# A change to a kernel

A Trainium2 kernel in Tile. Each change is traced through the code before it is run; then its result is given, and at the end why.

## The inputs

From the reference program:

~~~python
D_MODEL = 1024
BATCH = 1
SEQ = 4096
DEPTH = 1
ATTN_WIDTH = D_MODEL // 2
HGRN_WIDTH = D_MODEL - ATTN_WIDTH
MIX_WIDTH = ATTN_WIDTH + HGRN_WIDTH
ATTN_HEAD_DIM = 64
ATTN_HEADS = ATTN_WIDTH // ATTN_HEAD_DIM
HGRN_EXPAND = 128
HGRN_HEADS = HGRN_WIDTH // HGRN_EXPAND
DILATED_PATTERNS = ((128, 1), (512, 4), (2048, 16))
ATTN_BLOCK = 128
ROPE_THETA = 500000.0
ROPE_DIMS = ATTN_HEAD_DIM // 4
HGRN_CHUNK = 64
NORM_EPS = 1e-6
IN_COLS = 4 * ATTN_WIDTH + 4 * HGRN_WIDTH
kernel_name = "hymba_dilated_attn_hgrn2_hybrid"
_first_inputs = setup_inputs
_narrow_inputs = setup_inputs
_drawn_inputs = setup_inputs
def setup_inputs(seed: int = 0) -> dict:
    key = jax.random.key(seed)
    ks = jax.random.split(key, 10)
    x = jax.random.normal(ks[0], (BATCH, SEQ, D_MODEL), jnp.float32)
    offset = jax.random.randint(ks[1], (BATCH, 1), 0, 4096, dtype=jnp.int32)
    positions = (offset + jnp.arange(SEQ, dtype=jnp.int32)[None, :]).astype(jnp.int32)
    w_in = jax.random.normal(ks[2], (DEPTH, D_MODEL, IN_COLS), jnp.float32) * D_MODEL ** -0.5
    w_out = jax.random.normal(ks[3], (DEPTH, MIX_WIDTH, D_MODEL), jnp.float32) * MIX_WIDTH ** -0.5
    mix_norm_w = 1.0 + 0.02 * jax.random.normal(ks[4], (DEPTH, D_MODEL), jnp.float32)
    attn_out_norm_w = 1.0 + 0.02 * jax.random.normal(ks[5], (DEPTH, ATTN_WIDTH), jnp.float32)
    hgrn_out_norm_w = 1.0 + 0.02 * jax.random.normal(ks[6], (DEPTH, HGRN_WIDTH), jnp.float32)
    hgrn_lb_raw = 0.1 * jax.random.normal(ks[7], (DEPTH + 1, HGRN_WIDTH), jnp.float32)
    final_norm_w = 1.0 + 0.02 * jax.random.normal(ks[8], (D_MODEL,), jnp.float32)
    return {"x": x, "positions": positions, "w_in": w_in, "w_out": w_out,
            "mix_norm_w": mix_norm_w, "attn_out_norm_w": attn_out_norm_w,
            "hgrn_out_norm_w": hgrn_out_norm_w, "hgrn_lb_raw": hgrn_lb_raw,
            "final_norm_w": final_norm_w}
def setup_inputs(seed=0):
    import zlib
    import numpy as np
    out = dict(_first_inputs(seed))
    spreads = {}
    factors = {}
    for name, (base, spread) in spreads.items():
        noise = np.random.default_rng([zlib.crc32(name.encode()), seed]).standard_normal(out[name].shape)
        drawn = base * np.exp(spread * noise) if base else spread * noise
        out[name] = __import__('jax').numpy.asarray(drawn.astype(out[name].dtype))
    for name, factor in factors.items():
        out[name] = (out[name] * factor).astype(out[name].dtype)
    return out
def setup_inputs(seed=0):
    out = dict(_narrow_inputs(seed))
    wider = {'mix_norm_w': 3.6,
     'attn_out_norm_w': 8.65,
     'hgrn_out_norm_w': 8.59,
     'hgrn_lb_raw': 12.0,
     'final_norm_w': 3.37}
    for name, times in wider.items():
        mean = out[name].mean()
        out[name] = (mean + times * (out[name] - mean)).astype(out[name].dtype)
    return out
def setup_inputs(seed=0):
    import zlib
    import numpy as np
    out = dict(_drawn_inputs(seed))
    spreads = {}
    factors = {}
    for name, (base, spread) in spreads.items():
        noise = np.random.default_rng([zlib.crc32(name.encode()), seed]).standard_normal(out[name].shape)
        drawn = base * np.exp(spread * noise) if base else spread * noise
        out[name] = __import__('jax').numpy.asarray(drawn.astype(out[name].dtype))
    for name, factor in factors.items():
        out[name] = (out[name] * factor).astype(out[name].dtype)
    return out
~~~

## The kernel

This version passes the check below.

~~~python
from contextlib import ExitStack
import numpy as np
import concourse.bacc as bacc
import concourse.bass as bass
import concourse.tile as tile
from concourse import mybir
from concourse._compat import with_exitstack
from concourse.bass_utils import run_bass_kernel_spmd
F32 = mybir.dt.float32
F32R = mybir.dt.float32r
I32 = mybir.dt.int32
U8 = mybir.dt.uint8
AF = mybir.ActivationFunctionType
ALU = mybir.AluOpType
AX = mybir.AxisListType
PSUM = bass.MemoryType.PSUM
DRAM = bass.MemoryType.DRAM
S = 4096
D = 1024
NB = 32
KT = 8
NH = 8
EPS = 1e-6
NEG = -1e30
TWO_PI = 6.283185307179586
C1 = 6.28125
C2 = float(np.float32(1.9353071795e-03))
C3 = TWO_PI - C1 - C2
MAGIC = 12582912.0
BIG = 1.0e19
ORDER = ["A0", "A1", "A2", "A3", "H0", "H1", "H2", "H3"]
def cols(t, r, d, j, n, p=slice(None)):
    a = r + d * 128 * j
    return t[p, a : a + d * (128 * n - 1) + 1 : d]
@with_exitstack
def layer(ctx: ExitStack, tc: tile.TileContext, x, xT, xP, pos, w_in, w_out, nw, anw, hnw, lbraw, fnw,
          ident_in, mask_in, trih_in, invf_in, out):
    nc = tc.nc
    V, A, G, T = nc.vector, nc.scalar, nc.gpsimd, nc.tensor
    dma = nc.sync.dma_start
    const = ctx.enter_context(tc.tile_pool(name="const", bufs=1))
    dram = ctx.enter_context(tc.tile_pool(name="scratch", bufs=1, space=DRAM))
    ps_p = ctx.enter_context(tc.tile_pool(name="ps_p", bufs=2, space=PSUM))
    ps_t = ctx.enter_context(tc.tile_pool(name="ps_t", bufs=3, space=PSUM))
    ps_o = ctx.enter_context(tc.tile_pool(name="ps_o", bufs=1, space=PSUM))
    ps_h = ctx.enter_context(tc.tile_pool(name="ps_h", bufs=1, space=PSUM))
    qk_d = [dram.tile([128, 4, S], F32, name=f"qk_d{p}") for p in range(4)]
    v_d = [dram.tile([S, 2, 128], F32, name=f"v_d{p}") for p in range(4)]
    sg_d = dram.tile([S, 512], F32, name="sg_d")
    y_d = dram.tile([S, D], F32, name="y_d")
    ml_d = dram.tile([NH, 2, 2, S], F32, name="ml_d")
    omlb_d = dram.tile([1, 512], F32, name="omlb_d")
    rstd_d = dram.tile([1, S], F32, name="rstd_d")
    ident = const.tile([128, 128], F32, name="ident")
    mask = const.tile([128, 256], F32, name="mask")
    trih = const.tile([128, 128], F32, name="trih")
    caus = const.tile([128, 128], U8, name="caus")
    nwt = const.tile([128, KT], F32, name="nwt")
    nnwt = const.tile([128, KT], F32, name="nnwt")
    mid = ExitStack()
    wp = mid.enter_context(tc.tile_pool(name="wp", bufs=8))
    xp = mid.enter_context(tc.tile_pool(name="xp", bufs=2))
    one = ExitStack()
    p1p = one.enter_context(tc.tile_pool(name="p1p", bufs=4))
    rcos = const.tile([128, NB, 8], F32, name="rcos")
    rsin = const.tile([128, NB, 8], F32, name="rsin")
    ssq = const.tile([128, NB], F32, name="ssq")
    rstd = const.tile([128, NB], F32, name="rstd")
    nrstd = const.tile([128, NB], F32, name="nrstd")
    dma(nwt, nw)
    V.tensor_scalar(nnwt, nwt, -1.0, None, op0=ALU.mult)
    def rotary_tables():
        su = p1p
        pt = su.tile([128, NB], I32, name="pt", bufs=1)
        pf = su.tile([128, NB], F32, name="pf", bufs=1)
        inv = su.tile([128, 8], F32, name="inv", bufs=1)
        dma(pt, pos)
        dma(inv, invf_in)
        V.tensor_copy(pf, pt)
        ang = su.tile([128, NB, 8], F32, name="ang", bufs=1)
        kk = su.tile([128, NB, 8], F32, name="kk", bufs=1)
        wrap = su.tile([128, NB, 8], F32, name="wrap", bufs=1)
        G.tensor_tensor(ang, pf.unsqueeze(2).to_broadcast([128, NB, 8]), inv.unsqueeze(1).to_broadcast([128, NB, 8]),
                        op=ALU.mult)
        G.tensor_scalar(kk, ang, 1.0 / TWO_PI, MAGIC, op0=ALU.mult, op1=ALU.add)
        G.tensor_scalar(kk, kk, MAGIC, None, op0=ALU.subtract)
        for c in (C1, C2, C3):
            V.scalar_tensor_tensor(ang, kk, -c, ang, op0=ALU.mult, op1=ALU.add)
        lim = 3.1415925
        G.tensor_scalar(kk, ang, TWO_PI / 4, None, op0=ALU.add)
        G.tensor_scalar(wrap, kk, TWO_PI / 2, -TWO_PI, op0=ALU.is_gt, op1=ALU.mult)
        G.tensor_tensor(kk, kk, wrap, op=ALU.add)
        for t in (ang, kk):
            G.tensor_scalar(t, t, lim, -lim, op0=ALU.min, op1=ALU.max)
        A.activation(rsin, ang, AF.Sin)
        A.activation(rcos, kk, AF.Sin)
    def constants():
        for t, src in ((ident, ident_in), (mask, mask_in), (trih, trih_in)):
            dma(t, src)
        V.tensor_scalar(caus, trih, 0.0, None, op0=ALU.is_gt)
    def lower_bounds():
        lb = p1p.tile([4, 2, 128], F32, name="lb", bufs=1)
        mx = p1p.tile([4, 128], F32, name="lbm", bufs=1)
        dma(lb, lbraw.rearrange("t (h e) -> h t e", h=4))
        V.tensor_max(mx, lb[:, 0], lb[:, 1])
        for t in range(2):
            V.tensor_sub(lb[:, t], lb[:, t], mx)
        A.activation(lb, lb, AF.Exp)
        V.tensor_add(mx, lb[:, 0], lb[:, 1])
        V.reciprocal(mx, mx)
        V.tensor_mul(mx, mx, lb[:, 1])
        dma(omlb_d.rearrange("o (h e) -> (o h) e", h=4), mx)
    def rsqrt(pool, u, n, scale, eps, tag):
        m = pool.tile([128, n], F32, name=tag + "m")
        V.tensor_scalar(m, u, scale, eps, op0=ALU.mult, op1=ALU.add)
        r = pool.tile([128, n], F32, name=tag + "r")
        A.activation(r, m, AF.Ln)
        A.activation(r, r, AF.Exp, scale=-0.5)
        q = pool.tile([128, n], F32, name=tag + "q")
        V.tensor_mul(q, r, r)
        V.tensor_mul(q, q, m)
        V.tensor_scalar(q, q, -0.5, 1.5, op0=ALU.mult, op1=ALU.add)
        V.tensor_mul(r, r, q)
        return r
    def after(i, j):
        tc.add_manual_dep(i.ins, j.ins.name, mybir.DependencyInfo(mybir.DependencyClass.NoSync, mybir.DependencyReason.DATA),
                          reason="order of accumulation groups in a bank")
    def fetch_w(g, k, rp, tag, bufs):
        raw = rp.tile([128, 512], F32, name=tag, bufs=bufs)
        dma(raw, w_in[g, k])
        return raw
    def load_w(g, wp, n, rp, tag, bufs, raws=()):
        for k in range(KT):
            raw = raws[k] if k < len(raws) else fetch_w(g, k, rp, tag, bufs)
            hi = wp.tile([128, 512], F32R, name="whi", bufs=n)
            lo = wp.tile([128, 512], F32R, name="wlo", bufs=n)
            if ORDER[g][0] == "H":
                parts = ((slice(0, 128), nnwt), (slice(128, 512), nwt))
            else:
                parts = ((slice(0, 512), nwt),)
            for c, s in parts:
                if False:
                    V.tensor_scalar(hi[:, c], raw[:, c], s[:, k : k + 1], None, op0=ALU.mult)
                else:
                    A.activation(hi[:, c], raw[:, c], AF.Copy, scale=s[:, k : k + 1])
                V.scalar_tensor_tensor(lo[:, c], raw[:, c], s[:, k : k + 1], hi[:, c].bitcast(F32),
                                       op0=ALU.mult, op1=ALU.subtract)
            yield hi, lo
    def load_x(b, lo_eng):
        res = []
        with tc.high_priority():
            for h in range(2):
                raw = xp.tile([128, 512], F32, name="raw", bufs=3)
                dma(raw, xT[b, :, h * 512 : (h + 1) * 512])
                hi = xp.tile([128, 512], F32R, name="xhi", bufs=4)
                lo = xp.tile([128, 512], F32R, name="xlo", bufs=4)
                A.activation(hi, raw, AF.Copy)
                lo_eng.tensor_tensor(lo, raw, hi.bitcast(F32), op=ALU.subtract)
                res.append((hi, lo))
        return res
    def project(X, W):
        ps = ps_p.tile([128, 512], F32, name="proj")
        for k in range(KT):
            hi, lo = X[k // 4]
            c = slice((k % 4) * 128, (k % 4 + 1) * 128)
            whi, wlo = W[k]
            T.matmul(ps, hi[:, c], whi, start=(k == 0), stop=False)
            T.matmul(ps, hi[:, c], wlo, start=False, stop=False)
            T.matmul(ps, lo[:, c], whi, start=False, stop=(k == KT - 1))
        return ps
    def load_pair(t):
        res = []
        with tc.high_priority():
            for q in range(4):
                raw = xp.tile([128, 512], F32, name="raw", bufs=3)
                dma(raw, xP[t, :, q * 512 : (q + 1) * 512])
                hi = xp.tile([128, 512], F32R, name="xhi", bufs=4)
                lo = xp.tile([128, 512], F32R, name="xlo", bufs=4)
                A.activation(hi, raw, AF.Copy)
                G.tensor_tensor(lo, raw, hi.bitcast(F32), op=ALU.subtract)
                res.append((hi, lo))
        return res
    def accumulate(groups):
        first = None
        for k in range(KT):
            for g, (o, pairs) in enumerate(groups):
                for n, (l, r) in enumerate(pairs(k)):
                    m = T.matmul(o, l, r, start=first is None, stop=(k == KT - 1 and g == len(groups) - 1 and n == 2))
                    if first is None:
                        first = m
                    elif k == 0 and n == 0:
                        after(m, first)
    def project_T(X, W):
        ps = ps_p.tile([128, 512], F32, name="proj")
        def pairs(c):
            def f(k):
                xs = slice(k % 2 * 256, k % 2 * 256 + 256)
                (xh, xl), (wh, wl) = X[k // 2], W[k]
                return (wh[:, c], xh[:, xs]), (wh[:, c], xl[:, xs]), (wl[:, c], xh[:, xs])
            return f
        accumulate([(ps[:, 256 * n : 256 * (n + 1)], pairs(slice(128 * n, 128 * (n + 1)))) for n in range(2)])
        return ps
    def project_N(X, W):
        ps = ps_p.tile([128, 512], F32, name="proj")
        def pairs(n):
            def f(k):
                a = k % 2 * 256 + n * 128
                xs, c = slice(a, a + 128), slice(256, 512)
                (xh, xl), (wh, wl) = X[k // 2], W[k]
                return (xh[:, xs], wh[:, c]), (xh[:, xs], wl[:, c]), (xl[:, xs], wh[:, c])
            return f
        accumulate([(ps[:, 256 * n : 256 * (n + 1)], pairs(n)) for n in range(2)])
        return ps
    def row_sums(b):
        s2 = p1p.tile([128, 2], F32, name="s2")
        for h in range(2):
            xr = xp.tile([128, 512], F32, name="raw", bufs=3)
            dma(xr, x[b * 128 : (b + 1) * 128, h * 512 : (h + 1) * 512])
            A.activation(xr, xr, AF.Square, accum_out=s2[:, h : h + 1])
        V.tensor_add(ssq[:, b : b + 1], s2[:, 0:1], s2[:, 1:2])
    def row_stats(b):
        r = rsqrt(p1p, ssq[:, b : b + 1], 1, 1.0 / D, EPS, "rs")
        V.tensor_copy(rstd[:, b : b + 1], r)
        V.tensor_scalar(nrstd[:, b : b + 1], r, -1.0, None, op0=ALU.mult)
    def sigm(e):
        V.tensor_scalar(e, e, BIG, 1.0, op0=ALU.min, op1=ALU.add)
        A.activation(e, e, AF.Ln)
        A.activation(e, e, AF.Exp, scale=-1.0)
    def attn_rows(pool, p, b, ps, gv, pt_):
        bs = slice(b * 128, (b + 1) * 128)
        rt = pool.tile([128, 512], F32, name="rt")
        A.activation(rt, ps, AF.Copy, scale=rstd[:, b : b + 1])
        t2 = pool.tile([128, 4, 16], F32, name="rot")
        c = rt[:, 0:256].rearrange("p (q e) -> p q e", q=4)
        sn = rsin[:, b : b + 1, :].to_broadcast([128, 4, 8])
        V.scalar_tensor_tensor(t2[:, :, 0:8], c[:, :, 8:16], -1.0, sn, op0=ALU.mult, op1=ALU.mult)
        V.tensor_mul(t2[:, :, 8:16], c[:, :, 0:8], sn)
        c4 = c[:, :, 0:16].rearrange("p q (h e) -> p q h e", h=2)
        V.tensor_mul(c4, c4, rcos[:, b : b + 1, :].unsqueeze(1).to_broadcast([128, 4, 2, 8]))
        V.tensor_add(c[:, :, 0:16], c[:, :, 0:16], t2)
        hl = pool.tile([128, 2, 128], F32R, name="hl")
        rv = rt[:, 256:384].rearrange("p (q e) -> p q e", q=2)
        V.tensor_copy(hl[:, :, 0:64], rv)
        G.tensor_tensor(hl[:, :, 64:128], rv, hl[:, :, 0:64].bitcast(F32), op=ALU.subtract)
        dma(v_d[p][bs], hl.bitcast(F32))
        for q in range(2):
            T.transpose(pt_[:, q * 128 : (q + 1) * 128], rt[:, q * 128 : (q + 1) * 128], ident)
        st = pool.tile([128, 4, 128], F32R, name="stk")
        sf = st.rearrange("p n c -> p (n c)")
        A.activation(sf[:, 0:256], pt_, AF.Copy)
        V.tensor_sub(sf[:, 256:512], pt_, sf[:, 0:256].bitcast(F32))
        dma(qk_d[p][:, :, bs], st.bitcast(F32))
        e = pool.tile([128, 128], F32, name="sg")
        A.activation(e, rt[:, 384:512], AF.Exp, scale=-1.0)
        sigm(e)
        V.tensor_mul(e, e, rt[:, 384:512])
        V.tensor_mul(e, e, gv)
        dma(sg_d[bs, p * 128 : (p + 1) * 128], e)
    hst = {}
    def load_vec(pool, name):
        p = int(name[1])
        c = slice(p * 128, (p + 1) * 128)
        v0 = pool.tile([128, 128], F32, name="gv0" + name[0], bufs=3 if name[0] == "A" else 2)
        dma(v0, (anw if name[0] == "A" else hnw)[:, c].partition_broadcast(128))
        if name[0] == "A":
            return v0
        v1 = pool.tile([128, 2], F32, name="gv1", bufs=2)
        dma(v1[:, 0:1], omlb_d[:, c].rearrange("o c -> c o"))
        V.tensor_scalar(v1[:, 1:2], v1[:, 0:1], -1.0, None, op0=ALU.mult)
        return v0, v1
    def hgrn_gates(t, ps):
        omlb, nomlb = hvec[1][:, 0:1], hvec[1][:, 1:2]
        rb = hp.tile([128, 256], F32, name="hrb", bufs=2)
        dma(rb, rstd_d[:, t * 256 : (t + 1) * 256].partition_broadcast(128))
        z = hp.tile([128, 2, 256], F32, name="hz", bufs=1)
        e = hp.tile([128, 2, 256], F32, name="he", bufs=1)
        V.tensor_tensor(z, ps.rearrange("p (a c) -> p a c", a=2), rb.unsqueeze(1).to_broadcast([128, 2, 256]), op=ALU.mult)
        A.activation(e, z, AF.Exp, scale=-1.0)
        sigm(e)
        G.tensor_tensor(z[:, 1], z[:, 1], e[:, 1], op=ALU.mult)
        cum = hp.tile([128, 256], F32, name="hcum", bufs=1)
        A.activation(cum, e[:, 0], AF.Ln, scale=nomlb, bias=1.0)
        V.tensor_tensor_scan(cum, keep, cum, 0.0, op0=ALU.mult, op1=ALU.add)
        half = hp.tile([128, 2], F32, name="hhalf", bufs=1)
        V.tensor_scalar(half, cum[:, 127:256:128], 0.5, None, op0=ALU.mult)
        for n in range(2):
            c = slice(128 * n, 128 * (n + 1))
            V.tensor_scalar(cum[:, c], cum[:, c], half[:, n : n + 1], None, op0=ALU.subtract)
        ea = hp.tile([128, 256], F32, name="hea", bufs=2)
        A.activation(ea, cum, AF.Exp)
        A.activation(cum, cum, AF.Exp, scale=-1.0)
        qd = hp.tile([128, 256], F32, name="hqd", bufs=2)
        G.tensor_tensor(qd, z[:, 1], ea, op=ALU.mult)
        kd = hp.tile([128, 256], F32, name="hkd", bufs=2)
        V.scalar_tensor_tensor(kd, e[:, 0], omlb, cum, op0=ALU.mult, op1=ALU.mult)
        return qd, kd, ea
    def hgrn_values(t, ps):
        n0 = 2 * t % 4
        if n0 == 0:
            hst["gv"] = hp.tile([128, 4, 256], F32, name="hgv", bufs=2)
            hst["ss"] = hp.tile([128, 4], F32, name="hss", bufs=2)
        gv = hst["gv"][:, n0 : n0 + 2]
        for n in range(2):
            b = 2 * t + n
            A.activation(gv[:, n], ps[:, 256 * n : 256 * (n + 1)], AF.Copy, scale=rstd[:, b : b + 1])
        e = hp.tile([128, 2, 128], F32, name="heg", bufs=1)
        A.activation(e, gv[:, :, 0:128], AF.Exp, scale=-1.0)
        sigm(e)
        G.tensor_tensor(gv[:, :, 0:128], gv[:, :, 0:128], e, op=ALU.mult)
        G.tensor_tensor(gv[:, :, 0:128], gv[:, :, 0:128], hvec[0].unsqueeze(1).to_broadcast([128, 2, 128]), op=ALU.mult)
    def hgrn_block(hh, b, qd, kd, g):
        st = hst
        vo = st["gv"][:, b % 4, 128:256]
        p = ps_h.tile([128, 512], F32, name=f"hp{b % 2 + 1}")
        T.matmul(p[0:64, 0:128], kd[:, 0:64], qd, start=True, stop=True)
        T.matmul(p[64:128, 64:128], kd[:, 64:128], qd[:, 64:128], start=True, stop=True)
        T.transpose(p[:, 384:512], kd, ident)
        k = hp.tile([128, 128], F32, name="hk", bufs=2)
        A.activation(k, p[:, 384:512], AF.Copy)
        att = atts[b % 2]
        V.copy_predicated(att[0:64, :], caus[0:64, :], p[0:64, 0:128])
        V.copy_predicated(att[64:128, 64:128], caus[64:128, 64:128], p[64:128, 64:128])
        kv = T.matmul(p[:, 128:256], k, vo, start=True, stop=True)
        po = p[:, 256:384]
        o1 = T.matmul(po, att, vo, start=True, stop=(b == 0))
        after(o1, kv)
        if b > 0:
            sp = hp.tile([128, 128], F32, name="hs", bufs=2)
            V.tensor_scalar(sp, st["R"], st["g"], g, op0=ALU.mult, op1=ALU.mult)
            T.matmul(po, qd, sp, start=False, stop=True)
        R = hp.tile([128, 128], F32, name="hR", bufs=2)
        if b > 0:
            V.tensor_add(R, p[:, 128:256], sp)
        else:
            V.tensor_copy(R, p[:, 128:256])
        st["R"], st["g"] = R, g
        A.activation(vo, po, AF.Copy)
        sq = hp.tile([128, 128], F32, name="hsq", bufs=1)
        A.activation(sq, vo, AF.Square, accum_out=st["ss"][:, b % 4 : b % 4 + 1])
        if b % 4 == 3:
            r = rsqrt(hp, st["ss"], 4, 1.0 / 128, EPS, "hr")
            gv = st["gv"]
            for i in range(4):
                V.scalar_tensor_tensor(gv[:, i, 128:256], gv[:, i, 128:256], r[:, i : i + 1], gv[:, i, 0:128],
                                       op0=ALU.mult, op1=ALU.mult)
            b0 = b - 3
            dma(y_d[b0 * 128 : (b0 + 4) * 128, 512 + hh * 128 : 512 + (hh + 1) * 128].rearrange("(i p) c -> p i c", p=128),
                gv[:, :, 128:256])
    def load_qk(h, c0, n):
        cs = slice(c0, c0 + n)
        qk = qk_d[h // 2][64 * (h % 2) : 64 * (h % 2) + 64]
        for t, u0, u1 in ((K1, 1, 3), (Q1, 0, 0), (Q2, 2, 2)):
            dma(t[0:64, cs].bitcast(F32), qk[:, u0, cs])
            dma(t[64:128, cs].bitcast(F32), qk[:, u1, cs])
    def score(h, d, r, j0, ml, loc):
        ps = ps_t.tile([128, 512], F32, name="att")
        pt = tp.tile([128, 512], F32, name="pt", bufs=5)
        off = 0
        parts = []
        for j in (j0, j0 + 1):
            nk = 2 if j else 1
            o = ps[:, off : off + 128 * nk]
            ks = (r, d, j - nk + 1, nk)
            T.matmul(o, cols(Q1, r, d, j, 1), cols(K1, *ks), start=True, stop=False)
            T.matmul(o, cols(Q2, r, d, j, 1), cols(K1, *ks), start=False, stop=True)
            parts.append((j, nk, o, off))
            off += 128 * nk
        for j, nk, o, off in parts:
            if d == 1:
                m, l = ml[:, 0, j, 2:3], ml[:, 1, j, 2:3]
            else:
                c = j * d + r
                m, l = ml[:, 0, c : c + 1], ml[:, 1, c : c + 1]
            p_ = pt[:, off : off + 128 * nk]
            V.tensor_tensor_reduce(out=p_, in0=o, in1=mask[:, 256 - 128 * nk : 256], scale=-0.125, scalar=3e38,
                                   op0=ALU.add, op1=ALU.min, accum_out=m)
            A.activation(p_, p_, AF.Exp, scale=-1.0, bias=m, accum_out=l)
            for k in range(nk):
                loc[(j - nk + 1 + k, j)] = pt[:, off + 128 * k : off + 128 * (k + 1)]
    def flip(d, j0, nb, loc):
        units = [(k, q) for k in (j0, j0 + 1) for q in (k, k + 1) if q < nb]
        w = 128 * len(units)
        ps = ps_t.tile([128, 512], F32, name="att")
        for n, u in enumerate(units):
            T.transpose(ps[:, n * 128 : (n + 1) * 128], loc[u], ident)
        ph = tp.tile([128, 512], F32R, name="ph", bufs=4)
        pl = tp.tile([128, 512], F32R, name="pl", bufs=4)
        A.activation(ph[:, :w], ps[:, :w], AF.Copy)
        V.tensor_sub(pl[:, :w], ps[:, :w], ph[:, :w].bitcast(F32))
        return {u: (ph, pl, n * 128) for n, u in enumerate(units)}
    def weigh(seq, out):
        po = ps_o.tile([128, 512], F32, name="po")
        steps = [(v, pp[:, o : o + 128 * n], c, n) for (v, (ph, pl, o), c, n) in seq for pp in (ph, pl)]
        for s, (v, rh, c, n) in enumerate(steps):
            T.matmul(po[:, 128 * c : 128 * (c + n)], v, rh, start=(s == 0), stop=(s == len(steps) - 1))
        return po
    def other(po, o, c=slice(0, 512)):
        t = tp.tile([128, 512], F32, name="pot", bufs=2)
        A.activation(t[o : o + 64, c], po[64 - o : 128 - o, c], AF.Copy)
        return t[o : o + 64, c]
    def exchange(h, di, ml, nat):
        d = (16, 4)[di]
        md = ml_d[h, di]
        for q in range(2):
            dma(md[q].rearrange("(b i r) -> i b r", i=128, r=d), ml[:, q, :].rearrange("i (b r) -> i b r", r=d))
        mr = tp.tile([32, 2, 128], F32, name="mr", bufs=1)
        dma(mr, md.rearrange("q (b i) -> b q i", i=128))
        return mr
    def arrive(di, mr, nat):
        ps = ps_t.tile([128, 2, 32], F32, name="att")
        for q in range(2):
            T.transpose(ps[:, q], mr[:, q], ident[0:32, 0:32])
        V.tensor_copy(nat[:, :, :, di], ps)
    def head(h):
        p, i = h // 2, h % 2
        nat = tp.tile([128, 2, NB, 3], F32, name="nat", bufs=2)
        pend = []
        for di, d in enumerate((16, 4, 1)):
            nb = NB // d
            sv = v_d[p].rearrange("(j p r) q c -> p r j q c", p=128, r=d)
            ml = nat if d == 1 else tp.tile([128, 2, NB], F32, name="ml", bufs=2)
            loc = {}
            ready = []
            for r in range(d):
                loc[r] = {}
                for j in range(0, nb, 2):
                    ready.append(("s", r, j))
            flips = [(r, j, min(j + 2, nb - 2)) for r in range(d) for j in range(0, nb, 2)]
            fl, carry, grp = {}, None, []
            vh = None
            for n in range(len(ready) + 2):
                if n < len(ready):
                    _, r, j = ready[n]
                    score(h, d, r, j, ml, loc[r])
                    yield 1.0
                done = n - 2
                while flips and flips[0][0] * (nb // 2) + flips[0][2] // 2 <= done:
                    r, j, _ = flips.pop(0)
                    first = (j % 4 == 0) if d != 16 else (r % 2 == 0)
                    if first:
                        vh = tp.tile([128, 4, 128], F32R, name="vh", bufs=3)
                        if d == 16:
                            for n2 in range(2):
                                dma(vh[:, 2 * n2 : 2 * n2 + 2].bitcast(F32), sv[:, r + n2, :, i, :])
                        else:
                            dma(vh.bitcast(F32), sv[:, r, j : j + 4, i, :])
                        fl = {}
                    f = flip(d, j, nb, loc[r])
                    fl.update({(r,) + u: x for u, x in f.items()})
                    yield 1.0
                    if first:
                        continue
                    if d == 16:
                        r0 = r - 1
                        seq = [(vh[:, 2 * n2], fl[(r0 + n2, 0, 0)], 2 * n2, 2) for n2 in range(2)]
                        seq += [(vh[:, 2 * n2 + 1], fl[(r0 + n2, 1, 1)], 2 * n2 + 1, 1) for n2 in range(2)]
                        po = weigh(seq, None)
                        pv = po.rearrange("p (r u) -> p r u", r=2)
                        V.tensor_tensor(OA[0:64].rearrange("p (u r) -> p r u", r=16)[:, r0 : r0 + 2, :],
                                        pv[0:64], other(po, 0).rearrange("p (r u) -> p r u", r=2), op=ALU.add)
                        yield 1.0
                        continue
                    j0 = j - 2
                    if j0 == 0:
                        carry = None
                    seq = [(vh[:, n2], fl[(r, j0 + n2, j0 + n2)], n2, 2) for n2 in (0, 2, 1)]
                    seq.append((vh[:, 3], fl[(r, j0 + 3, j0 + 3)], 3, 1))
                    if carry is not None:
                        seq.append(carry + (0, 1))
                    po = weigh(seq, None)
                    if j0 + 4 < nb:
                        carry = (vh[:, 3], fl[(r, j0 + 3, j0 + 4)])
                    if d == 4:
                        V.tensor_tensor(cols(OA, r, 4, j0, 4, slice(64, 128)), po[64:128], other(po, 64), op=ALU.add)
                        yield 1.0
                        continue
                    g = j0 // 4
                    if g % 2 == 0:
                        o1 = tp.tile([128, 512], F32, name="o1", bufs=2)
                    c1 = slice(256 * (g % 2), 256 * (g % 2 + 1))
                    for e, c in ((0, slice(0, 256)), (64, slice(256, 512))):
                        V.tensor_tensor(o1[e : e + 64, c1], po[e : e + 64, c], other(po, e, c), op=ALU.add)
                    if h + 1 < NH and g:
                        load_qk(h + 1, 512 * (g - 1), 512)
                        if g == 7:
                            load_qk(h + 1, 512 * g, 512)
                    yield 1.0
                    if g % 2:
                        yield from finish(h, 4 * (g - 1), o1, nat)
                if di and n == 3:
                    arrive(di - 1, pend.pop(), nat)
            if d != 1:
                pend.append(exchange(h, di, ml, nat))
    def finish(h, b0, o1, nat):
        bs = slice(b0 * 128, (b0 + 8) * 128)
        sg = tp.tile([128, 8, 64], F32, name="sgt", bufs=1)
        dma(sg, sg_d[bs, 64 * h : 64 * h + 64].rearrange("(i p) c -> p i c", p=128))
        nm, ls = nat[:, 0, b0 : b0 + 8], nat[:, 1, b0 : b0 + 8]
        top = tp.tile([128, 8], F32, name="top", bufs=1)
        V.tensor_reduce(top, nm, axis=AX.X, op=ALU.min)
        wt = tp.tile([128, 8, 3], F32, name="wt", bufs=1)
        V.tensor_sub(wt, top.unsqueeze(2).to_broadcast([128, 8, 3]), nm)
        A.activation(wt, wt, AF.Exp)
        dw = tp.tile([128, 8, 3], F32, name="dw", bufs=1)
        V.tensor_mul(dw, wt, ls)
        den = tp.tile([128, 8], F32, name="den", bufs=1)
        V.reduce_sum(den, dw, axis=AX.X)
        V.tensor_mul(den, den, den)
        pr = tp.tile([128, 8, 3, 64], F32, name="pr", bufs=1)
        for u in range(4):
            ps = ps_t.tile([128, 2, 3, 64], F32, name="att")
            b = u // 2 * 4 + u % 2
            for n in range(2):
                c = slice((b0 + b + 2 * n) * 128, (b0 + b + 2 * n + 1) * 128)
                T.transpose(ps[:, n, 0:2].rearrange("p a b -> p (a b)"), OA[:, c], ident)
            T.transpose(ps[:, :, 2], o1[:, u * 128 : (u + 1) * 128], ident)
            bs2 = slice(b, b + 3, 2)
            V.tensor_tensor(pr[:, bs2], ps, wt[:, bs2].unsqueeze(3).to_broadcast([128, 2, 3, 64]), op=ALU.mult)
            yield 1.0
        num = tp.tile([128, 8, 64], F32, name="num", bufs=1)
        G.tensor_tensor(num, pr[:, :, 0], pr[:, :, 1], op=ALU.add)
        G.tensor_tensor(num, num, pr[:, :, 2], op=ALU.add)
        sq = pr[:, :, 0]
        A.activation(sq, num, AF.Square)
        ss = tp.tile([128, 8], F32, name="nss", bufs=1)
        V.reduce_sum(ss, sq, axis=AX.X)
        V.scalar_tensor_tensor(ss, den, 64 * EPS, ss, op0=ALU.mult, op1=ALU.add)
        r = rsqrt(tp, ss, 8, 1.0 / 64, 0.0, "nr")
        G.tensor_tensor(num, num, r.unsqueeze(2).to_broadcast([128, 8, 64]), op=ALU.mult)
        G.tensor_tensor(num, num, sg, op=ALU.mult)
        dma(y_d[bs, 64 * h : 64 * h + 64].rearrange("(i p) c -> p i c", p=128), num)
        yield 0.5
    HEAD_COST = 48 * 2 + 24 + 4 * 4.5
    def attention():
        for c0 in range(0, S, 1024):
            load_qk(0, c0, 1024)
            yield 0.0
        for h in range(NH):
            yield from head(h)
    def take(budget):
        while budget > 0 and queue:
            c = next(queue[0], None)
            if c is None:
                queue.pop(0)
            else:
                budget -= c
        return budget
    w1 = one.enter_context(tc.tile_pool(name="w1", bufs=8))
    W4 = [[], [], []]
    for n, t in enumerate(load_w(0, wp, 8, p1p, "wraw", 4)):
        W4[0].append(t)
        if n == 0:
            X = load_x(0, G)
            rotary_tables()
    ps0 = project(X, W4[0])
    row_sums(0)
    X1 = load_x(1, V)
    raws = [fetch_w(1, k, p1p, "wraw", 4) for k in range(4)]
    constants()
    gv = [load_vec(p1p, n) for n in ORDER[:3]]
    tc.strict_bb_all_engine_barrier()
    A.preload_act_table_set("natural_log_exp_and_others")
    def rows(g, b, ps):
        attn_rows(p1p, g, b, ps, gv[g], ps_t.tile([128, 256], F32, name="att"))
    with tc.high_priority():
        row_stats(0)
    rows(0, 0, ps0)
    for g in range(3):
        if g:
            W4[g] = list(load_w(g, w1, 16, p1p, "wraw", 4, raws if g == 1 else ()))
            rows(g, 0, project(X, W4[g]))
        ps0 = project(X1, W4[g])
        if g == 0:
            row_sums(1)
            row_stats(1)
        rows(g, 1, ps0)
    X = load_x(2, G)
    for b in range(2, NB):
        row_sums(b)
        row_stats(b)
        Xn = load_x(b + 1, G) if b + 1 < NB else None
        for g in range(3):
            rows(g, b, project(X, W4[g]))
        X = Xn
        if b == 5:
            lower_bounds()
    one.close()
    two = ExitStack()
    big = two.enter_context(tc.tile_pool(name="big", bufs=1))
    tp = two.enter_context(tc.tile_pool(name="tp", bufs=2))
    Q1 = big.tile([128, S], F32R, name="Q1")
    K1 = big.tile([128, S], F32R, name="K1")
    Q2 = big.tile([128, S], F32R, name="Q2")
    OA = big.tile([128, S], F32, name="OA")
    queue = [attention()]
    HOLD = 7
    rate = NH * HEAD_COST / (5 * NB + 4.0 + -4 - HOLD)
    left = 0.0
    W = list(load_w(3, wp, 8, xp, "raw", 3))
    X = load_x(0, G)
    with tc.tile_pool(name="p1b", bufs=2) as p1b:
        pr_ = ps_h.tile([128, 512], F32, name="hp1")
        T.transpose(pr_[0:32, 0:128], rstd, ident)
        rr = p1b.tile([32, 128], F32, name="rr", bufs=1)
        V.tensor_copy(rr, pr_[0:32, 0:128])
        dma(rstd_d.rearrange("o (b p) -> (o b) p", p=128), rr)
        gv3 = load_vec(p1b, ORDER[3])
        for b in range(NB):
            Xn = load_x(b + 1, G) if b + 1 < NB else None
            attn_rows(p1b, 3, b, project(X, W), gv3, ps_h.tile([128, 256], F32, name="hp1"))
            X = Xn
            if b < 4:
                next(queue[0])
            if b >= HOLD:
                left = take(left + rate)
    three = ExitStack()
    hp = three.enter_context(tc.tile_pool(name="hp", bufs=1))
    atts = []
    for i in range(2):
        t = hp.tile([128, 128], F32, name=f"att{i}", bufs=1)
        V.memset(t, 0.0)
        atts.append(t)
    keep = hp.tile([128, 256], F32, name="keep", bufs=1)
    V.memset(keep, 1.0)
    V.memset(keep[:, 0:256:128], 0.0)
    W = list(load_w(4, wp, 8, xp, "raw", 3))
    X = load_pair(0)
    for g in range(4, 8):
        hvec = load_vec(hp, ORDER[g])
        for t in range(NB // 2):
            qd, kd, ea = hgrn_gates(t, project_T(X, W))
            hgrn_values(t, project_N(X, W))
            if (g, t) != (7, NB // 2 - 1):
                X = load_pair((t + 1) % (NB // 2))
            for n in range(2):
                c = slice(128 * n, 128 * (n + 1))
                hgrn_block(g - 4, 2 * t + n, qd[:, c], kd[:, c], ea[:, 128 * n + 127 : 128 * n + 128])
                left = take(left + rate)
        if g < 7:
            W = list(load_w(g + 1, wp, 8, xp, "raw", 3))
    def fetch_wo(n, k, rp, tag, bufs):
        raw = rp.tile([128, 512], F32, name=tag, bufs=bufs)
        dma(raw, w_out[k * 128 : (k + 1) * 128, n * 512 : (n + 1) * 512])
        return raw
    def split_wo(raw, hi, lo):
        A.activation(hi, raw, AF.Copy)
        V.tensor_sub(lo, raw, hi.bitcast(F32))
        return hi, lo
    def load_y(b):
        res = []
        for hf in range(2):
            yt = xp.tile([128, 512], F32, name="raw", bufs=3)
            dma(yt, y_d[b * 128 : (b + 1) * 128, hf * 512 : (hf + 1) * 512])
            pt_ = ps_h.tile([128, 512], F32, name=f"hp{hf + 1}")
            for k in range(4):
                c = slice(k * 128, (k + 1) * 128)
                T.transpose(pt_[:, c], yt[:, c], ident)
            hi = xp.tile([128, 512], F32R, name="xhi", bufs=4)
            lo = xp.tile([128, 512], F32R, name="xlo", bufs=4)
            A.activation(hi, pt_, AF.Copy)
            V.tensor_sub(lo, pt_, hi.bitcast(F32))
            res.append((hi, lo))
        return res
    WO = [[], []]
    for k in range(KT):
        raw = fetch_wo(0, k, xp, "raw", 3)
        WO[0].append(split_wo(raw, wp.tile([128, 512], F32R, name="whi", bufs=8), wp.tile([128, 512], F32R, name="wlo", bufs=8)))
    three.close()
    fp = two.enter_context(tc.tile_pool(name="fp", bufs=2))
    raws = [fetch_wo(1, k, fp, "woraw", 4) for k in range(4)]
    fnwt = fp.tile([128, D], F32, name="fnwt", bufs=1)
    dma(fnwt, fnw.partition_broadcast(128))
    take(10 ** 9)
    Y = [load_y(0), load_y(1)]
    ps0 = [project(Y[0], WO[0]), project(Y[1], WO[0])]
    w1hi = big.tile([128, S], F32R, name="w1hi", tag="Q1")
    w1lo = big.tile([128, S], F32R, name="w1lo", tag="K1")
    xr4 = big.tile([128, S], F32, name="xr4", tag="Q2")
    for k in range(KT):
        raw = raws[k] if k < 4 else fetch_wo(1, k, fp, "woraw", 4)
        c = slice(k * 512, (k + 1) * 512)
        WO[1].append(split_wo(raw, w1hi[:, c], w1lo[:, c]))
    xrs = {}
    def residual(b, n, ps):
        if b not in xrs:
            xrs[b] = xr4[:, b % 4 * D : (b % 4 + 1) * D]
            dma(xrs[b], x[b * 128 : (b + 1) * 128, :])
        cn = slice(n * 512, (n + 1) * 512)
        V.tensor_add(xrs[b][:, cn], ps, xrs[b][:, cn])
    def final_norm(b):
        xr = xrs.pop(b)
        ss = fp.tile([128, 2], F32, name="fss")
        for n in range(2):
            sq = fp.tile([128, 512], F32, name="fsq")
            A.activation(sq, xr[:, n * 512 : (n + 1) * 512], AF.Square, accum_out=ss[:, n : n + 1])
        V.tensor_add(ss[:, 0:1], ss[:, 0:1], ss[:, 1:2])
        r = rsqrt(fp, ss[:, 0:1], 1, 1.0 / D, EPS, "fr")
        V.scalar_tensor_tensor(xr, xr, r, fnwt, op0=ALU.mult, op1=ALU.mult)
        dma(out[b * 128 : (b + 1) * 128, :], xr)
    for b in range(2):
        residual(b, 0, ps0[b])
    for b in range(2):
        residual(b, 1, project(Y[b], WO[1]))
        final_norm(b)
    Yn = load_y(2)
    for b in range(2, NB):
        Yb, Yn = Yn, load_y(b + 1) if b + 1 < NB else None
        for n in range(2):
            residual(b, n, project(Yb, WO[n]))
        final_norm(b)
    two.close()
    mid.close()
def kernel(x, positions, w_in, w_out, mix_norm_w, attn_out_norm_w, hgrn_out_norm_w, hgrn_lb_raw, final_norm_w):
    f = np.float32
    xs = np.ascontiguousarray(x[0])
    xT = np.ascontiguousarray(xs.reshape(NB, 128, KT, 128).transpose(0, 3, 2, 1)).reshape(NB, 128, D)
    idx = []
    for name in ORDER:
        p = int(name[1])
        if name[0] == "A":
            for t in range(4):
                idx.append(np.arange(128) + 512 * t + 128 * p)
        else:
            for t in (1, 0, 3, 2):
                idx.append(np.arange(128) + 2048 + 512 * t + 128 * p)
    idx = np.concatenate(idx)
    w = np.ascontiguousarray(w_in[0][:, idx].reshape(KT, 128, 8, 512).transpose(2, 0, 1, 3))
    i = np.arange(128)
    t1 = np.where(i[:, None] <= i[None, :], 0.0, NEG).astype(f)
    t2 = np.where(i[:, None] >= i[None, :], 0.0, NEG).astype(f)
    arrays = {
        "x": xs,
        "xT": xT,
        "xP": np.ascontiguousarray(xs.reshape(NB // 2, 256, KT, 128).transpose(0, 3, 2, 1)).reshape(NB // 2, 128, 2 * D),
        "pos": np.ascontiguousarray(positions[0].reshape(NB, 128).T),
        "w_in": w,
        "w_out": np.ascontiguousarray(w_out[0]),
        "nw": np.ascontiguousarray(mix_norm_w[0].reshape(KT, 128).T),
        "anw": np.ascontiguousarray(attn_out_norm_w[0].reshape(1, 512)),
        "hnw": np.ascontiguousarray(hgrn_out_norm_w[0].reshape(1, 512)),
        "lbraw": np.ascontiguousarray(hgrn_lb_raw),
        "fnw": np.ascontiguousarray(final_norm_w.reshape(1, D)),
        "ident_in": np.eye(128, dtype=f),
        "mask_in": np.concatenate([t1, t2], axis=1),
        "trih_in": ((i[:, None] <= i[None, :]) - 0.5).astype(f),
        "invf_in": np.tile((f(500000.0) ** (-np.arange(8, dtype=f) * f(0.125))).astype(f), (128, 1)),
    }
    nc = bacc.Bacc("TRN2", target_bir_lowering=False, num_devices=1)
    args = [nc.dram_tensor(n, a.shape, mybir.dt.from_np(a.dtype), kind="ExternalInput").ap() for n, a in arrays.items()]
    o = nc.dram_tensor("out", (S, D), F32, kind="ExternalOutput").ap()
    with tile.TileContext(nc, schedule_with_timeline_sim=True) as tc:
        layer(tc, *args, o)
    r = run_bass_kernel_spmd(nc, [arrays], core_ids=[0])
    return r.results[0]["out"].reshape(1, S, D)
~~~

## The check

Each version is built for the chip and then run in the instruction-level simulator with its race detector on. The run must end, and the outputs must be finite and agree with the reference within bounds. A version can fail by a data race, a semaphore race, a deadlock, NaN or inf, wrong values, a read of memory that it has not written, or a refusal by the build. The simulator fills memory that was never written with NaN and refuses most reads of bytes that still belong to an earlier tile. Tile gives a tile its slot at its first write; tiles of one tag take their slots in the order in which the code first writes them, while other ready work may be reordered; a deadlock over slots is found when the kernel is built. The race detector takes semaphore waits and drains, with what follows from them, as order. Queue order serves between TensorE's matmuls and transposes, except in the row-tile case below; on another engine it does not order a compute instruction's write after an earlier compute instruction's read, whatever the distance. It also counts as data races, when nothing orders them, two engines on one PSUM bank and 32-partition quadrant, reads included; two matmuls from different row tiles of one tiling mode into one bank and quadrant; and two Pool instructions in which different Q7 cores both read or both write the same 16 partitions, the cores being counted from each operand's start partition. A wait on an engine's compute instruction covers its earlier compute instructions. Most reads of SBUF or PSUM bytes last written under another tensor's name are refused, padding included.

## Change 1, to the kernel above

~~~diff
--- before.py
+++ after.py
@@ -312,14 +312,12 @@
         st = hst
         vo = st["gv"][:, b % 4, 128:256]
         p = ps_h.tile([128, 512], F32, name=f"hp{b % 2 + 1}")
-        T.matmul(p[0:64, 0:128], kd[:, 0:64], qd, start=True, stop=True)
-        T.matmul(p[64:128, 64:128], kd[:, 64:128], qd[:, 64:128], start=True, stop=True)
+        T.matmul(p[:, 0:128], kd, qd, start=True, stop=True)
         T.transpose(p[:, 384:512], kd, ident)
         k = hp.tile([128, 128], F32, name="hk", bufs=2)
         A.activation(k, p[:, 384:512], AF.Copy)
         att = atts[b % 2]
-        V.copy_predicated(att[0:64, :], caus[0:64, :], p[0:64, 0:128])
-        V.copy_predicated(att[64:128, 64:128], caus[64:128, 64:128], p[64:128, 64:128])
+        V.copy_predicated(att, caus, p[:, 0:128])
         kv = T.matmul(p[:, 128:256], k, vo, start=True, stop=True)
         po = p[:, 256:384]
         o1 = T.matmul(po, att, vo, start=True, stop=(b == 0))
~~~

### Trace

1. The diff in order.
 - First hunk lines: two score matmuls into `p[0:64, 0:128]` and `p[64:128, 64:128]` become one `T.matmul(p[:, 0:128], kd, qd, ...)`, in the same tile `hp1`/`hp2`.
 - Second: two `V.copy_predicated` calls on quarter regions become one over `att, caus, p[:, 0:128]`. No tags, semaphores or pool sizes change.

2. Shapes. `kd` and `qd` are [128,128] fp32 slices of [128,256] tiles, and the output is [128,128] at bytes 0–511 of one 2 KiB bank. `caus` is U8 [128,128], `att` F32 [128,128]. Only one data input of the copy is in PSUM. All start at partition 0, so the operands are legal.

3. Does the new `start=True` disturb another group in the bank? The Trainium skill's PSUM page says that it clears the written bits of the whole bank over the quadrants written, not the data. The score matmul is the first write of `p`; the transpose at 384:512, `kv` and `o1` follow with their own starts. `after(o1, kv)` still orders `kv` before the `po` group, and only `po` accumulates (`T.matmul(po, qd, sp, start=False, stop=True)`). Nothing is open when the score is written. Closed.

4. Who orders the accesses? The copy reads columns 0:128 of `p` written by TensorE; Tile tracks that dependence, and same-bank accesses of different engines within a tensor are serialized. The removed row split takes no manual dependency with it. Closed.

5. Which elements reach `att`? `trih_in` is +0.5 where i <= j, so `caus` is 1 for key s <= query t. The newly computed block s in 64..127, t in 0..63 has s > t everywhere, so it is never copied, and `att` keeps its memset 0 there. For the kept elements the contraction is the same 128 channels. If every intermediate is acceptable, the output is unchanged.

6. What is the magnitude in the newly computed block? In `hgrn_gates`, `cum` is the scan of ln f over 128 rows, reset by `keep` at columns 0 and 128. `half` is half its last value. `ea = exp(cum - half)`, and `cum` becomes `exp(-(cum - half))`. So the product for channel c at (s,t) carries exp(cum_t - cum_s). For s > t this is positive in the exponent: near s = 127, t = 0 it is nearly the whole decay of 128 rows.

7. How large is the decay? `A.activation(cum, e[:, 0], AF.Ln, scale=nomlb, bias=1.0)` gives ln(1 - omlb·sigmoid(z)). `omlb` is the softmax share of row 1 of `hgrn_lb_raw`, whose spread is 0.1·12 = 1.2; a difference of two rows has spread about 1.7. Thus omlb > 0.95 needs a difference above 2.94, about 1.73 deviations: some 4 percent, near 20 of 512 channels. z has spread near 1 (normalized x, `w_in` scaled by D^-0.5, norm weight near 1). At omlb 0.95 the mean ln f is about -0.72, so 128 rows give about -92; at 0.98, about -98; near 1, about -103.

8. Is that finite in fp32? The largest float is about exp(88.7). The factors alone are safe: `qd` and `kd` reach about exp(50). Their product at the far corner reaches about exp(92) to exp(103), less small factors for q and 1 - f. These overflow to inf. There are 32 chunks in each of 4 heads, so many corners are tried.

9. Did the former matmuls meet this? The first took s in 0..63 and the second s, t in 64..127. Their positive exponents span at most 63 rows: about 63·0.8 = 50, well below 88. Their remaining elements with s <= t have nonpositive exponents. The omitted block was exactly the one whose span exceeds 64 rows.

10. Does masking close it? The copy keeps inf out of `att`, so the output itself would stay finite. The inf still stands in PSUM as a matmul result, and the copy reads it as a data operand. Whether every intermediate is tested is not printed in the kernel; the check names NaN or inf as a failure without limiting it to outputs.

11. Weighing: layout, order, bank bits and masking all hold. The one fault is non-finite scores in the masked corner for strongly decaying channels, met with these inputs on every schedule. The forecast is non-finite values on the way, with a remaining chance that the predicated copy hides them.

Verdict before the run: it produces NaN or inf (chance of passing: 24 in 100).

### Result

The version produced NaN or inf.

~~~text
NonfiniteError: hp1_10599 has 298 nonfinite elements, 1.81884765625%
~~~

## Trying a fix

Steps 6 to 10 found this fault. `hp1_10599` is a tile of `hgrn_block`; 298 of 16384 elements is 1.81884765625 percent, one [128, 128] score result. The merged `T.matmul` is the line at fault. A repair must leave the corner p[64:128, 0:64] finite and written for the merged copy.

~~~diff
--- before.py
+++ after.py
@@ -313,5 +313,7 @@
         vo = st["gv"][:, b % 4, 128:256]
         p = ps_h.tile([128, 512], F32, name=f"hp{b % 2 + 1}")
-        T.matmul(p[:, 0:128], kd, qd, start=True, stop=True)
+        T.matmul(p[0:64, 0:128], kd[:, 0:64], qd, start=True, stop=True)
+        T.matmul(p[64:128, 64:128], kd[:, 64:128], qd[:, 64:128], start=True, stop=True)
+        T.matmul(p[64:128, 0:64], ident[:, 64:128], ident[:, 0:64], start=True, stop=True)
         T.transpose(p[:, 384:512], kd, ident)
         k = hp.tile([128, 128], F32, name="hk", bufs=2)
~~~

The two score matmuls have the spans that stayed finite before. Disjoint columns of the identity give exact zeros in the masked corner, so the single `copy_predicated` reads only written, finite words. All three matmuls contract 128 channels and so share their row tile, and no accumulation is open when they start. The added matmul could meet a build rule, but its shape and start partition resemble its neighbour's. The single copy is kept, and passing is likely. Chance of passing: 93 in 100.

The patched version passed the check.

The run confirms that the patch cures the fault: the overflowing block is no longer computed, its corner of `p` holds zeros, and `att` is the same as before the change. It gives up the merged score matmul; three matmuls stand where the change had one and the earlier kernel two. The single `copy_predicated` is kept. The patched version was not run on a chip.

## Why change 1 failed

The check's rule decides the case: NaN or inf fails a version. It does not limit that to outputs, and here it was applied to a matmul result in PSUM that `caus` would have kept out of `att`.

Before the change the row split protected these lines: no positive exponent crossed more than 63 rows, about 50 against the fp32 limit of about 88.7, and the far corner was neither written nor read. By the code the output would have stayed finite, so a chip would likely be unharmed; it was not run.

The trace in hindsight. Steps 6 to 9 decided it: the sign of the exponent for s > t, the size of the decay, and the fp32 limit. Recounted, the 1.73 deviations, about 4 percent of 512 channels, and -92 to -103 hold.

Step 1 is false in "two `V.copy_predicated` calls on quarter regions": `att[0:64, :]` is a 64 × 128 half, and only the second is a 64 × 64 quarter.

Step 9 holds for the longest span only in "exactly the one whose span exceeds 64 rows": the omitted block spans 1 row (s = 64, t = 63) to 127 rows (s = 127, t = 0).

Step 10 left open whether intermediates are tested; the result settles that, since the error names a PSUM tile. The patched version keeps the merged copy, which passed once the corner was finite.

To carry over. When a change makes a kernel compute elements that a mask will drop, bound their values too, using the widened inputs; where the factors are exponentials of opposite sign, bound the exponent of the product. The check rejects NaN or inf in a matmul result that a masked copy reads as a data operand, even where the mask would drop it.
